# A change to a kernel

A Trainium2 kernel in raw Bass. Each change is traced through the code before it is run; then its result is given, and at the end why.

## The inputs

From the reference program:

~~~python
D_MODEL = 1024
BATCH = 1
SEQ = 256
DEPTH = 2
CHUNK = 64
GDN_HEADS = 4
GDN_DK = 128
GDN_DV = 128
CONV_WIDTH = 4
SWA_HEADS = 8
SWA_KV_HEADS = 2
SWA_DH = 64
SWA_WINDOW = 128
SWA_ROT_DIM = SWA_DH // 4
ROPE_THETA = 500000.0
RET_HEADS = 4
RET_DK = 256
RET_DV = 512
RET_THETA = 10000.0
FFN_DENSE = 2816
N_EXPERTS = 8
TOP_K = 2
FFN_EXPERT = 3584
ALPHA = (2.0 * DEPTH) ** 0.25
BETA = (8.0 * DEPTH) ** -0.25
LN_EPS = 1e-5
NORM_EPS = 1e-6
MASK_VALUE = -1e30
A_QK = GDN_HEADS * GDN_DK
A_V = GDN_HEADS * GDN_DV
B_Q = SWA_HEADS * SWA_DH
B_KV = SWA_KV_HEADS * SWA_DH
EVEN_WIDTHS = (2 * A_QK + A_V, A_V, GDN_HEADS, GDN_HEADS, B_Q, B_KV, B_KV)
EVEN_PROJ = 2 * A_QK + 2 * A_V + 2 * GDN_HEADS + B_Q + 2 * B_KV
D_MIX_EVEN = A_V + B_Q
RET_QK = RET_HEADS * RET_DK
RET_V = RET_HEADS * RET_DV
ODD_WIDTHS = (RET_QK, RET_QK, RET_V, RET_V)
ODD_PROJ = 2 * RET_QK + 2 * RET_V
kernel_name = "hybrid_gdn_swa_retention_moe_block"
~~~

The reference program's inputs, by name, type and shape:

~~~text
x: float32 [1, 256, 1024]
c: float32 [1, 1024]
positions: int32 [1, 256]
cond_w: float32 [2, 1024, 6144]
cond_b: float32 [2, 6144]
ln_w: float32 [2, 2, 1024]
ln_b: float32 [2, 2, 1024]
ev_w_in: float32 [1, 1024, 2824]
ev_conv_w: float32 [1, 4, 1536]
ev_a_log: float32 [1, 4]
ev_dt_bias: float32 [1, 4]
ev_gdn_norm_w: float32 [1, 128]
ev_sinks: float32 [1, 8]
ev_w_out: float32 [1, 1024, 1024]
ffn_w_up: float32 [1, 1024, 5632]
ffn_w_down: float32 [1, 2816, 1024]
od_w_in: float32 [1, 1024, 6144]
od_gn_w: float32 [1, 2048]
od_w_out: float32 [1, 2048, 1024]
moe_w_router: float32 [1, 1024, 8]
moe_b_router: float32 [1, 8]
moe_w_up: float32 [1, 8, 1024, 7168]
moe_w_down: float32 [1, 8, 3584, 1024]
~~~

## The kernel

This version passes the check below. Parts that the changes do not touch are left out, as marked.

~~~python
from contextlib import ExitStack
import numpy as np
import concourse.bass as bass
from concourse import mybir
ALU = mybir.AluOpType
ACT = mybir.ActivationFunctionType
AX = mybir.AxisListType
F32 = mybir.dt.float32
F32R = mybir.dt.float32r
I32 = mybir.dt.int32
P = 128
D = 1024
SEQ = 256
NT = SEQ // P
KC = D // P
CHUNK = 64
GH, GD = 4, 128
NTH = NT * GH
# ... lines 19 to 21 left out
SH, SKV, SD = 8, 2, 64
SG = SH // SKV
SROT = SD // 8
RH, RK, RV = 4, 256, 512
FFN = 2816
NE = 8
FFE = 3584
UNIT = 4096
# ... lines 30 to 47 left out
def constant_table():
# ... lines 49 to 75 left out
    parts["ret"] = ret.reshape(P, -1) * RK ** -0.5
    return parts
def psum_plan(plan):
# ... lines 79 to 82 left out
    for key in plan:
        if key[0] == "cond_rows":
            use(ROWS_BANK, *key)
            if key == ("cond_rows", len(COND_BATCHES) - 1):
                turn, shared = 0, 8
        else:
            use(turn % shared, *key)
            turn += 1
    return at, count
BY_TILE = (0, 2, 1, 3)
# ... lines 93 to 100 stand in the diff
MIX_COND = (6, 7, 8, 9)
END_COND = (((0, 10), (0, 11), (1, 0), (1, 1), (1, 2), (1, 3)), tuple((1, u) for u in range(4, 10)), ((1, 10), (1, 11)))
def stream_units():
    c = lambda l, *n: [("cond", l, i) for i in n]
    e = lambda *n: [("ev_in", i) for i in n]
    order = c(0, *FIRST_COND) + e(0) + c(0, 4) + e(1) + c(0, 5) + e(2, 5) + c(0, 6) + e(4)
    order += c(0, 7) + e(3) + c(0, 8, 9, 10, 11) + c(1, *range(N_COND))
    order += [("ev_out", 0), ("ev_out", 1)]
    order += [("ffn_up", i) for i in range(FFN // 256)] + [("ffn_down", i) for i in range(6)]
    for h in range(RH):
        order += [("od_qk", h), ("od_v", h), ("od_g", h)]
    order += [("od_out", i) for i in range(4)]
    return order
def unit_parts(key):
    return 2 if key == ("ffn_down", 5) else 4
def pe_order():
    o = [("cT",), ("cond_rows", 0)]
# ... lines 118 to 125 stand in the diff
    o += [("att_T", i) for i in range(3)]
    for l in range(1, N_LEVELS):
        o += [("ax", l, t) for t in range(NT)]
        o += [("score", b, v) for b in range(3) for v in range(SKV)] if l == 1 else []
        o += [("xax", l, t) for t in range(NT)] if l < N_LEVELS - 1 else []
        o += [("yay", l, t) for t in range(NT)]
        o += [("cond_rows", 1)] if l == ROWS_LEVEL else []
        o += [("cond", 0, u) for u in LEVEL_COND.get(l, ())]
    o += [("u", t) for t in range(NT)] + [("w", t) for t in range(NT)]
    o += [("prob_T", b, v) for b in range(3) for v in range(SKV)] + [("pv", t) for t in range(NT)]
    for n in range(4):
        o += ([("ws", n)] if n else []) + ([("kv", n)] if n < 3 else [])
    o += [("go", t) for t in range(NT)] + [("cond_rows", 2)]
# ... lines 139 to 184 left out
class Steps:
    def __init__(self, eng, sem):
        self.eng, self.sem, self.n, self.base = eng, sem, 0, None
    def do(self, ins):
        ins.then_inc(self.sem, 1)
        self.n += 1
        return self.n
    def wait(self, n=None):
        n = self.n if n is None else n
        self.eng.wait_ge(self.sem, n if self.base is None else self.base + n)
    def then(self, ins):
        self.do(ins)
        self.wait()
# ... lines 198 to 207 left out
def trunk(nc, x, c, positions, cond_w, cond_b, ln_w, ln_b, ev_w_in, ev_conv_w, ev_a_log, ev_dt_bias,
# ... lines 209 to 216 left out
    with ExitStack() as ctx:
        def sb(name, shape, dt=F32):
            return ctx.enter_context(nc.sbuf_tensor(name, shape, dt))
        S = {n: ctx.enter_context(nc.semaphore(n)) for n in SEMS}
# ... lines 221 to 232 left out
        cpart, off = {}, 0
# ... lines 234 to 236 left out
        ident, ones = cpart["ident"], cpart["ones"]
# ... lines 238 to 249 left out
        W_AT, LO_AT, OWN_AT, TRIG_AT = 2 * D, 2 * D + 2 * BUFS * PART, 4 * D + 2 * BUFS * PART, ARENA - 2 * NT * NFREQ
# ... lines 251 to 259 left out
        arena = sb("arena", [P, ARENA])
# ... lines 261 to 273 left out
        def over_all(a, n):
            return a.unsqueeze(1).broadcast_to([P, n, a.shape[-1]])
        def per_row(a, n):
            return a.unsqueeze(2).broadcast_to([P, a.shape[-1], n])
        low, tiny = carver(arena[:, OWN_AT:TRIG_AT]), carver(small)
        up = low
        conv_flat = low(NF * 259)
        conv_x = conv_flat.rearrange("p (c t) -> p c t", c=NF)
# ... lines 282 to 288 stand in the diff
        amask = up(2048)
        att_qk = up(NT, SH + SKV, SD)
        att_flat = att_qk.rearrange("p t h d -> p (t h d)")
        att_v, att_qT, att_kT = up(NT, SKV * SD), up(NT, SG, P), up(NT, P)
        th = lambda a: a.rearrange("p (n j) -> p n j", n=NTH)
        X, Y = th(norm[:, 0:1024]), th(norm[:, 1024:2048])
        amasks = [th(amask[:, 0:1024]), th(amask[:, 1024:2048])]
        g_rhs, b_rhs, wT, vn = amasks[0], amasks[1], kbT, amasks[0]
        conv_blocks = conv_y.rearrange("p c (t j) -> p (c t) j", t=NT)
        o_tok, o_sq, aD = conv_blocks[:, 0:8], conv_blocks[:, 8:16], conv_blocks[:, 16:24]
# ... lines 299 to 302 left out
        by_tile = lambda lo, t: conv_y[:, lo:lo + GH, t * P:(t + 1) * P]
        zs = mod[:, 0:1024].rearrange("p (t n) -> p t n", t=NT)
        qkT = th(mod[:, 1024:2048])
        state = arena[:, 0:W_AT].rearrange("p (n h j) -> p n h j", n=4, h=GH)
        scores = conv_flat[:, 0:3072].rearrange("p (b h k) -> p b h k", b=3, h=SH)
        ln_flat = ln[:, :, :].rearrange("p a n -> p (a n)")
        pT = [r.rearrange("p (h q) -> p h q", h=SH)
              for r in (ln_flat[:, 0:1024], ln_flat[:, 1024:2048], att_flat[:, 0:1024])]
        ang_take = carver(amask)
        ang = [ang_take(NT, NFREQ) for _ in range(4)]
        sin_t, cos_t = trig[:, 0], trig[:, 1]
        rope_take = carver(norm)
        rope_tmp = [rope_take(NT, SH + SKV, SROT) for _ in range(4)]
# ... lines 316 to 320 left out
        cond_row = tiny(2 * N_COND)
        conv_w = tiny(48)
        ab_w = tiny(KC, 8)
        gdnw = tiny(P)
        bias_rows = tiny(P)
        cT, eps_n, eps_ln = tiny(KC), tiny(1), tiny(1)
        posf = tiny(NT)
# ... lines 328 to 333 stand in the diff
        l2_col = low(2 * NTH)
        sinks, mx3, sm3, mx, es = low(SH), low(3, SH), low(3, SH), low(NT, SH), low(NT, SH)
        low = carver(arena[:, OWN_AT + 2 * FFN // P * SEQ:TRIG_AT])
        ff_s, ff_a = low(2, NT, 256), low(2, NT, 256)
        low = carver(arena[:, OWN_AT + 2 * RH * RV // P * SEQ:TRIG_AT])
        ret_d, gnw, r_qk, r_qT = low(RH, 2 * P), low(2, RV), low(NT, 2, RK), low(4, SEQ)
# ... lines 340 to 343 left out
        r_tmp = [masks(2, P) for _ in range(4)]
# ... lines 345 to 353 left out
        logit, eq1, eq2, key_, l2 = (mt(NT, NE) for _ in range(5))
        m1, m2, i1, i2, e12 = (mt(NT) for _ in range(5))
# ... lines 356 to 366 left out
        units, landed, last_in, before = {}, [0] * RING, [None] * RING, {}
# ... lines 368 to 375 left out
        part_no, used, split_order = {}, {}, []
# ... lines 377 to 409 left out
        def slot_part(eng, key):
            _, w = weights(eng, *key[:-1])
# ... lines 412 to 424 left out
        def to_fill(pe, *key):
            b, n = fills[key]
            if n:
                pe.wait_ge(bank_free[b], n)
            return banks[b], bank_full[b]
        def filled(eng, *key):
            b, n = fills[key]
            eng.wait_ge(bank_full[b], n + 1)
            return banks[b], bank_free[b]
        def taken(eng, *key):
            b, n = fills[key]
            eng.wait_ge(bank_free[b], n + 1)
# ... lines 437 to 477 left out
        def _(sp):
# ... lines 479 to 502 left out
            def load(s, views):
                to = ring[:, s * UNIT:(s + 1) * UNIT]
                if not isinstance(views, list):
                    views = [views]
                for i, view in enumerate(views):
                    if view.shape[2] == D:
                        part = to.rearrange("p (k n) -> p k n", n=D)[:, 0:view.shape[1]]
                    else:
                        part = to.rearrange("p (k n) -> p k n", k=KC)[:, :, 256 * i:256 * i + view.shape[2]]
                    sp.dma_start(part, view).then_inc(weights_in[s], 16)
# ... lines 513 to 515 left out
            for key in stream_units():
                s, _ = units[key]
# ... lines 518 to 520 left out
            def expert_unit(e, u, a):
                slot = a % RING
                to = ring[:, slot * UNIT:(slot + 1) * UNIT]
# ... lines 524 to 568 left out
        def _(pe):
            mm = nc.tensor.matmul
# ... lines 571 to 573 left out
            nc.tensor.transpose(bank[:, 0:KC], c_row, ident[0:KC, 0:KC]).then_inc(full, 1)
            rows_next = [0]
            def cond_rows(n=1):
                for l, u in cond_order[rows_next[0]:rows_next[0] + n]:
                    b = BATCH_OF[l, u]
                    bank, full = to_fill(pe, "cond_rows", b) if (l, u) == COND_BATCHES[b][0] else (banks[ROWS_BANK], None)
                    _, w = weights(pe, "cond", l, u)
                    w = w.rearrange("p (k n) -> p k n", k=KC)
                    col = N_COND * l + u
                    for k in range(KC):
                        j = k % 4
                        last = mm(bank[32 * j:32 * j + 32, :], zc[:, k, 31 - col:63 - col], w[:, k],
                                  start=(l, u) == COND_BATCHES[b][0] and k < 4, stop=False)
                    last.then_inc(S["cond_used"], 1)
                    if (l, u) == COND_BATCHES[b][-1]:
                        for j in range(4):
                            last = mm(bank[32 * j:32 * j + 2 * N_COND, j * P:(j + 1) * P], ident[0:96, j:96:4],
                                      bias_rows[0:96], start=False, stop=True)
                        last.then_inc(bank_full[ROWS_BANK], 1)
                rows_next[0] += n
            def cond(l, u):
# ... lines 595 to 597 left out
                col = N_COND * l + u
# ... lines 599 to 613 left out
            def h_ready(n):
                return lambda half, t: pe.wait_ge(S["h_ready"], 4 * n + (2 * t + half if n else 2 * half + t) + 1)
            def part(*key):
                sem, count = low_mark[key]
                pe.wait_ge(S[sem], count)
                return [part_buffer(key, i) for i in range(2)]
            def project(key, stage, n=512, steps=None, second=None, second_at=(0, 1)):
                outs = [to_fill(pe, *key, t) for t in range(NT)]
                for j, t in steps or [(j, t) for j in range(4) for t in range(NT)]:
# ... lines 623 to 627 left out
                    for k in range(2):
                        kk = 2 * j + k
# ... lines 630 to 657 left out
            nc.tensor.transpose(bank[:, 0:48], conv_rows, ident[0:48, 0:48]).then_inc(full, 1)
            turn(0, h_ready(0))
            pe.wait_ge(S["nw_lo"], 1)
            narrow("ab", ab_rows)
            for u in range(3):
                for j in range(4):
                    w = part("ev_in", u, j)
                    for i in range(4):
                        bank, full = to_fill(pe, "ev_in", u, i)
                        for k in range(2):
                            kk = 2 * j + k
                            last = three(bank[:, 0:SEQ], [a[:, k, i * P:(i + 1) * P] for a in w],
                                         [a[:, kk] for a in (hT_hi, hT_lo)], kk == 0, kk == KC - 1)
# ... lines 671 to 673 left out
                        last.then_inc(S["piece_used"], 1)
                if u < 2:
                    cond_rows()
            def norms():
                pe.wait_ge(S["squared"], 1)
                bank, full = to_fill(pe, "l2")
# ... lines 680 to 685 stand in the diff
                    bank, full = to_fill(pe, "l2_row", i)
                    mm(bank[:], ones, norm[:, 512 * i:512 * i + 512], start=True, stop=True).then_inc(full, 1)
            project(("ev_in", 5), 0, 256)
            cond_rows()
# ... lines 690 to 707 stand in the diff
                pe.wait_ge(S[ready], 1)
                for t in range(NT):
                    bank, full = to_fill(pe, name, t)
                    for h in range(GH):
                        last = nc.tensor.transpose(bank[:, h * P:(h + 1) * P], block_of(t, h), ident)
                    last.then_inc(full, 1)
            cond_rows()
            for name, other in (("kk", lambda t, h: kbT[:, GH * t + h]), ("qk", qT)):
                for t in range(NT):
                    if name == "kk":
                        taken(pe, "b_row", t)
                    bank, full = to_fill(pe, name, t)
# ... lines 720 to 726 stand in the diff
                for h in range(GH):
                    last = nc.tensor.transpose(bank[:, h * P:(h + 1) * P], Y[:, GH * t + h], ident)
                last.then_inc(full, 1)
            pe.wait_ge(S["rope_done"], 2)
            for t in range(NT):
                bank, full = to_fill(pe, "att_T", t)
                for g in range(SG):
                    last = nc.tensor.transpose(
                        bank[:, g * P:(g + 1) * P],
                        att_qk[:, t, 2 * g:2 * g + 2].rearrange("p h d -> p (h d)"), ident)
                last.then_inc(full, 1)
            bank, full = to_fill(pe, "att_T", 2)
            for t in range(NT):
                last = nc.tensor.transpose(
                    bank[:, t * P:(t + 1) * P], att_qk[:, t, SH:SH + SKV].rearrange("p h d -> p (h d)"), ident)
            last.then_inc(full, 1)
            cond_rows()
            def products(key, lhs, rhs):
                bank, full = to_fill(pe, *key)
# ... lines 746 to 832 left out
            pe.wait_ge(S["q_dec"], 2)
# ... lines 834 to 962 left out
            mm(bank[:, 2 * NE:3 * NE], ones, mask[1], start=False, stop=True).then_inc(full, 1)
# ... lines 964 to 979 left out
            def item(it, last_one=False):
# ... lines 981 to 990 left out
                for u in range(N_UP):
                    bank, full = item_to_fill(pe, it, "up", u)
                    for half in range(2):
                        w = piece(u, half, lambda a: a.rearrange("p (k n) -> p k n", k=KC // 2))
                        for k in range(KC // 2):
                            kk = KC // 2 * half + k
# ... lines 997 to 1052 left out
        def _(act):
# ... lines 1054 to 1062 left out
            f(c_row, c_row, ACT.Silu).then_inc(S["c_act"], 1)
            def cond(l, u):
                if l == 1:
                    if u < 4:
                        act.wait_ge(S["h_ready"], 4)
                    elif u < 10:
                        act.wait_ge(S["h_ready"], 8)
# ... lines 1070 to 1074 left out
            def copy(key, to, view=None, func=ACT.Copy, scale=1.0):
                bank, free = filled(act, *key)
                src = bank[:] if view is None else view(bank)
                f(to, src, func, scale=scale).then_inc(free, 1)
            def turned(stage, order=(0, 1, 2, 3)):
                for i in order:
                    half, t = i // 2, i % 2
                    bank, _ = filled(act, "hT", stage, i)
# ... lines 1083 to 1085 left out
            def split_to(end):
                for key in split_order[at[0]:end]:
                    n = part_no[key]
                    if n >= BUFS:
                        part_read(act, split_order[n - BUFS])
                    f(part_buffer(key, 0), slot_part(act, key), ACT.Copy).then_inc(S["w_hi"], 1)
                at[0] = max(at[0], end)
            def split_ahead(*key):
                split_to(parts_ahead(key))
            heads = lambda b: b[:].rearrange("p (h j) -> p h j", h=GH)
# ... lines 1096 to 1103 left out
            for i in range(2):
                act.wait_ge(S["angle_ready"], i + 1)
                f(trig[:, i], ang[i], ACT.Sin).then_inc(S["trig_ready"], 1)
# ... lines 1107 to 1112 left out
            f(g_a, g_a, ACT.Exp, scale=-1.0).then_inc(S["gate_exp"], 1)
            f(g_b, g_b, ACT.Exp).then_inc(S["gate_exp"], 1)
            f(alog, alog, ACT.Exp).then_inc(S["gate_exp"], 1)
            def rows(u):
                for i in range(4):
                    copy(("ev_in", u, i), conv_x[:, 4 * u + i, CONV_W - 1:], lambda b: b[:, 0:SEQ])
            def gate_rows(i, name):
                act.wait_ge(S["conv_done"], i + 1)
                f(conv_y[:, GH * i:GH * i + GH], conv_y[:, GH * i:GH * i + GH], ACT.Silu).then_inc(S[name], 1)
            def square_rows(i, name):
                act.wait_ge(S[name], 1)
                return f(norm[:, 1024 * i:1024 * i + 1024].rearrange("p (c t) -> p c t", c=GH),
                         conv_y[:, GH * i:GH * i + GH], ACT.Square)
            act.wait_ge(S["pads_zero"], 1)
            for u in range(2):
                split_ahead("ev_in", u)
                rows(u)
            split_to(part_no["ev_in", 5, 0] + 1)
            gate_rows(0, "q_act")
            split_to(part_no["ev_in", 5, 1] + 1)
            square_rows(0, "q_act")
            split_to(part_no["ev_in", 5, 2] + 1)
            rows(2)
            split_to(part_no["ev_in", 4, 0] + 1)
# ... lines 1137 to 1147 stand in the diff
            split_to(part_no["ev_in", 3, 2] + 1)
            for t in range(NT):
# ... lines 1150 to 1167 stand in the diff
                copy(("att_T", t), att_qT[:, t], heads)
            copy(("att_T", 2), att_kT, lambda b: b[:, 0:NT * P].rearrange("p (t j) -> p t j", t=NT))
            for l in range(1, N_LEVELS):
                for t in range(NT):
                    copy(("ax", l, t), AXs[:, GH * t:GH * t + GH], heads)
                if l > 2:
                    b = l - 3
                    act.wait_ge(S["score_sub"], b + 1)
                    f(scores[:, b], scores[:, b], ACT.Exp).then_inc(S["prob_exp"], 1)
# ... lines 1177 to 1181 left out
            f(es, es, ACT.Exp).then_inc(S["sink_exp"], 1)
            for t in range(NT):
                copy(("u", t), U[:, GH * t:GH * t + GH], heads)
            for t in range(NT):
                copy(("w", t), wT[:, GH * t:GH * t + GH], heads)
            for b in range(3):
                for v in range(SKV):
                    copy(("prob_T", b, v), pT[b][:, SG * v:SG * v + SG], heads)
            for t in range(NT):
                copy(("go", t), o_tok[:, GH * t:GH * t + GH], heads)
            for t in range(NT):
                act.wait_ge(S["ssq_ready"], t + 1)
                f(rstd_o[:, GH * t:GH * t + GH], ssq[:, GH * t:GH * t + GH], ACT.Sqrt, bias=eps_n,
                  scale=1.0 / GD).then_inc(S["o_rstd"], 1)
# ... lines 1196 to 1223 left out
            def ffn_turned(u):
                bank, _ = filled(act, "ffn_T", u)
                f(ffT_hi[:, 2 * u:2 * u + 2], bank[:].rearrange("p (j s) -> p j s", j=2), ACT.Copy) \
                    .then_inc(S["rows_hi"], 1)
            for u in range(FFN // 256):
                split_ahead("ffn_up", u)
                for t in range(NT):
                    if u >= 2:
                        taken(act, "ffn_up", u - 2, t)
                    bank, _ = filled(act, "ffn_up", u, t)
                    f(ff_s[:, u % 2, t], bank[:, 0:256], ACT.Silu).then_inc(S["ffn_silu"], 1)
# ... lines 1235 to 1239 left out
                    ffn_turned(FFN // 256 - 1)
            normalise(1, True)
            def turned_rows(g):
                for t in range(NT):
                    bank, _ = filled(act, "ret_yT", g, t)
                    f(yT_hi[:, 4 * g:4 * g + 4, t * P:(t + 1) * P], heads(bank), ACT.Copy).then_inc(S["rows_hi"], 1)
# ... lines 1246 to 1251 stand in the diff
                    if h >= 2:
                        filled(act, "ret_y", h - 2, NT - 1)
                    copy(("od_v", h, t), r_v[:, h % 2, t])
                for t in range(NT):
                    copy(("ret_T", h, t), r_qT[:, :, t * P:(t + 1) * P], heads)
                split_ahead("od_g", h)
                act.wait_ge(S["ln_done"], 2 * NT)
                for t in range(NT):
                    if h >= 2:
                        act.wait_ge(S["ret_y"], 2 * (h - 2) + NT)
                    copy(("od_g", h, t), r_g[:, h % 2, t], func=ACT.Silu)
# ... lines 1263 to 1279 left out
            f(e12, e12, ACT.Exp).then_inc(S["route_exp"], 1)
            for half in range(2):
                bank, _ = filled(act, "rows_T", half)
                f(heT_hi[:, 4 * half:4 * half + 4], heads(bank), ACT.Copy).then_inc(S["tok_hi"], 1)
            def take(it, key, to, func=ACT.Copy):
                bank, free = item_filled(act, it, *key)
                f(to, bank[:], func).then_inc(free, 1)
# ... lines 1287 to 1297 left out
            def item(it, first=False, earlier=None):
# ... lines 1299 to 1307 left out
                for u in range(N_UNITS):
# ... lines 1309 to 1318 left out
                    if 2 <= u <= N_UP and u % 2 == 0:
                        bank, _ = item_filled(act, it, "act_T", u // 2 - 1)
                        f(eT_hi[:, 2 * u - 4:2 * u], heads(bank), ACT.Copy).then_inc(S["act_hi"], 1)
                    if u == N_UP + 1:
# ... lines 1323 to 1326 left out
                        for half in range(2):
                            bank, _ = item_filled(act, it, "rows_T", half)
                            f(heT_hi[:, 4 * half:4 * half + 4], heads(bank), ACT.Copy).then_inc(S["tok_hi"], 1)
# ... lines 1330 to 1335 left out
        def _(dve):
            V = Steps(dve, S["dve_step"])
            tt, ts, stt = nc.vector.tensor_tensor, nc.vector.tensor_scalar, nc.vector.scalar_tensor_tensor
            quad = lambda a, t: a[:, GH * t:GH * t + GH]
            heads = lambda b: b[:].rearrange("p (h j) -> p h j", h=GH)
# ... lines 1341 to 1346 left out
            for j in (64, 96):
                V.wait()
                V.do(tt(cond_row, cond_row, ident[:, j:j + 2 * N_COND], ALU.add))
            V.wait()
            bank, free = filled(dve, "cT")
            nc.vector.tensor_copy(zc[:, :, 31], bank[:, 0:KC]).then_inc(free, 1)
            def turns():
# ... lines 1354 to 1358 left out
                V.wait()
# ... lines 1360 to 1368 left out
            def modulate(l, shift):
                for half in range(2):
# ... lines 1371 to 1376 left out
                    V.wait()
                    for t in range(NT):
                        tt(hs[:, t, cols], hs[:, t, cols], mod[:, a:a + 512], ALU.add).then_inc(S["h_ready"], 1)
            def turned(stage, order=(0, 1, 2, 3), first=0):
                for n, i in enumerate(order, first):
# ... lines 1382 to 1384 left out
                    to = (slice(None), slice(4 * half, 4 * half + 4), slice(t * P, (t + 1) * P))
                    tt(hT_lo[to], bank[:].rearrange("p (k s) -> p k s", k=4), hT_hi[to].bitcast(F32),
                       ALU.subtract).then_inc(free, 1)
            at = [0]
            def split_to(end):
                for key in split_order[at[0]:end]:
                    dve.wait_ge(S["w_hi"], part_no[key] + 1)
                    tt(part_buffer(key, 1), slot_part(dve, key), part_buffer(key, 0).bitcast(F32),
                       ALU.subtract).then_inc(S["w_lo"], 1)
                at[0] = max(at[0], end)
            def split_ahead(*key):
                split_to(parts_ahead(key))
            def rest(it, n, slot, buf):
                split(dve, "w_hi", it, n + 1)
                at = ring[:, slot * UNIT + (n % 2) * PIECE:slot * UNIT + (n % 2 + 1) * PIECE]
                tt(w_lo[:, buf], at, w_hi[:, buf].bitcast(F32), ALU.subtract).then_inc(S["w_lo"], 1)
            rows_n = [0]
            def rows_turned(key, to, view):
# ... lines 1403 to 1406 left out
                tt(lo, view(bank), hi.bitcast(F32), ALU.subtract).then_inc(free, 1)
            def residual(l, gate, key, t, halves=(0, 1)):
# ... lines 1409 to 1417 left out
                for half in halves:
# ... lines 1419 to 1421 left out
                    else:
                        V.wait()
                    V.do(stt(hs[:, t, cols], xs[:, t, cols], ALPHA, hs[:, t, cols], ALU.mult, ALU.add))
            def moments(t):
                V.wait()
                for k in range(2):
                    V.do(nc.vector.bn_stats(stats[:, t, k], hs[:, t, 512 * k:512 * k + 512]))
                V.wait()
# ... lines 1430 to 1440 left out
            def stage_end(stage, rest_of_residual, l, shift, part_left=None):
                def modulated(t):
# ... lines 1443 to 1449 left out
                    V.wait()
                    for half in range(2):
                        cols = slice(512 * half, 512 * half + 512)
                        tt(hs[:, t, cols], hs[:, t, cols], mod[:, a + 512 * half:a + 512 * half + 512], ALU.add) \
                            .then_inc(S["h_ready"], 1)
# ... lines 1455 to 1480 left out
            def narrow_lo(w, n):
                dve.wait_ge(S["nw_hi"], n)
                tt(nw_lo[:], w, nw_hi[:].bitcast(F32), ALU.subtract).then_inc(S["nw_lo"], 1)
# ... lines 1484 to 1495 left out
            stt(g_a, g_c, -1.0, g_c, ALU.mult, ALU.max).then_inc(S["gate_in"], 1)
            ts(as8(g_b), ab[:, :, GH:2 * GH], -1.0, 80.0, ALU.mult, ALU.min).then_inc(S["gate_in"], 1)
            def split_part(u, j):
                split_to(part_no["ev_in", u, j] + 1)
# ... lines 1500 to 1516 left out
            dve.wait_ge(S["trig_ready"], 2)
            tt(g_rhs, per_row(g_tok, P), over_all(cpart["upto"], NTH), ALU.mult).then_inc(S["g_rhs"], 1)
            split_part(1, 2)
            tt(b_rhs, per_row(beta, P), over_all(ident, NTH), ALU.mult).then_inc(S["b_rhs"], 1)
            taken(dve, "convT")
            def conv(i, j):
                if j == 0:
                    for u in range(4):
                        taken(dve, "ev_in", i, u)
                else:
                    V.wait()
                for ch in range(GH * i, GH * i + GH):
                    w = conv_w[:, j * NF + ch:j * NF + ch + 1]
                    if j == 0:
                        last = ts(conv_y[:, ch], conv_x[:, ch, 0:SEQ], w, None, ALU.mult)
                    else:
                        last = stt(conv_y[:, ch], conv_x[:, ch, j:j + SEQ], w, conv_y[:, ch], ALU.mult, ALU.add)
                    if (j, ch) != (CONV_W - 1, GH * i + GH - 1):
                        V.do(last)
                if j == CONV_W - 1:
                    last.then_inc(S["conv_done"], 1)
            for i, parts in enumerate((((1, 3), (2, 0), (2, 1), (2, 2)), ((2, 3), (5, 0), (5, 1), (5, 2)),
                                       ((5, 3), (4, 0), (4, 1), (4, 2)))):
                for j, (u, n) in enumerate(parts):
                    split_part(u, n)
# ... lines 1542 to 1573 stand in the diff
                V.then(nc.vector.tensor_reduce(quad(g_col, t), quad(dec, t), AX.X, ALU.add))
                for h in range(GH):
                    n = GH * t + h
                    last = stt(dec[:, n], bank[:, h * P:(h + 1) * P], g_col[:, n:n + 1], cpart["upto"],
                               ALU.subtract, ALU.mult)
# ... lines 1579 to 1609 stand in the diff
                    bank, free = filled(dve, "score", b, v)
                    stt(scores[:, b, SG * v:SG * v + SG], heads(bank), SD ** -0.5, over_all(mask, SG),
                        ALU.mult, ALU.add).then_inc(free, 1)
                    taken(dve, "score", b, v)
                V.then(nc.vector.tensor_reduce(mx3[:, b], scores[:, b], AX.X, ALU.max))
            def subtract_max(b):
                tt(scores[:, b], scores[:, b], per_row(mx[:, BLOCKS[b][0]], P), ALU.subtract).then_inc(S["score_sub"], 1)
            def attention(l):
                if l == 1:
                    block_scores(2)
                if l == 2:
# ... lines 1621 to 1624 left out
                    tt(es, over_all(sinks, NT), mx, ALU.subtract).then_inc(S["sink_sub"], 1)
# ... lines 1626 to 1629 left out
            for l in range(1, N_LEVELS):
                if l < N_LEVELS - 1:
                    for t in range(NT):
                        bank, free = filled(dve, "xax", l, t)
                        taken(dve, *(("xax", l - 1, t) if l > 1 else ("xt", t)))
                        tt(quad(X, t), quad(X, t), heads(bank), ALU.subtract).then_inc(free, 1)
                for t in range(NT):
# ... lines 1637 to 1641 left out
                    tt(quad(Y, t), quad(Y, t), heads(bank), ALU.subtract).then_inc(free, 1)
                attention(l)
            taken(dve, "u", 0)
            nc.vector.tensor_copy(vn[0:CHUNK, 0:GH], U[0:CHUNK, 0:GH]).then_inc(S["v_first"], 1)
# ... lines 1646 to 1649 left out
            V.wait()
# ... lines 1651 to 1653 left out
            V.then(nc.vector.reciprocal(es, es))
            for t in range(NT):
                bank, free = filled(dve, "pv", t)
                tt(om[:, t, GH * GD:].rearrange("p (h d) -> p h d", d=SD), bank[:].rearrange("p (h d) -> p h d", d=SD),
                   per_row(es[:, t], SD), ALU.mult).then_inc(free, 1)
            for n in range(4):
                t, rows = n // 2, slice(CHUNK * (n % 2), CHUNK * (n % 2) + CHUNK)
                if n:
                    bank, free = filled(dve, "ws", n)
                    taken(dve, "u", t)
                    tt(quad(vn[rows], t), quad(U[rows], t), heads(bank)[rows], ALU.subtract).then_inc(free, 1)
                if n < 3:
                    bank, free = filled(dve, "kv", n)
                    if n == 0:
                        nc.vector.tensor_copy(state[:, 1], heads(bank)).then_inc(free, 1)
                    else:
# ... lines 1670 to 1676 stand in the diff
                        last.then_inc(free, 1)
            for t in range(NT):
                taken(dve, "go", t)
                V.then(tt(quad(o_sq, t), quad(o_tok, t), quad(o_tok, t), ALU.mult))
                nc.vector.tensor_reduce(quad(ssq, t), quad(o_sq, t), AX.X, ALU.add).then_inc(S["ssq_ready"], 1)
            for t in range(NT):
                taken(dve, "pv", t)
                dve.wait_ge(S["o_rstd"], t + 1)
                V.then(nc.vector.reciprocal(quad(rstd_o, t), quad(rstd_o, t)))
                V.then(tt(quad(o_tok, t), quad(o_tok, t), per_row(quad(rstd_o, t), P), ALU.mult))
                dve.wait_ge(S["z_w"], t + 1)
                tt(om[:, t, 0:GH * GD].rearrange("p (h d) -> p h d", h=GH), quad(o_tok, t),
                   zs[:, t].rearrange("p (h d) -> p h d", h=GH), ALU.mult).then_inc(S["mix_ready"], 1)
            turned(1, (2, 3, 0, 1))
            split_to(part_no["ev_out", 0, 0] + BUFS)
# ... lines 1692 to 1694 left out
            split_to(part_no["ffn_up", 0, 1])
            stage_end(0, lambda t: residual(0, 2, lambda t, half: ("ev_out", half, t), t, (1,)), 0, 3, part_no["ffn_up", 0, 1])
# ... lines 1697 to 1719 left out
            def rotate(h):
                for t in range(NT):
                    bank, free = filled(dve, "od_qk", h, t)
                    x1, x2 = (bank[:].rearrange("p (a n) -> p a n", a=2)[:, :, i * P:(i + 1) * P] for i in range(2))
# ... lines 1724 to 1729 left out
                    tt(r_tmp[3], x1, tabs[1], ALU.mult).then_inc(free, 1)
# ... lines 1731 to 1735 left out
            def head_norm(g):
                for t in range(NT):
                    bank, _ = filled(dve, "ret_y", g, t)
                    V.then(nc.vector.bn_stats(stats[:, t, 0], bank[:]))
                    nc.vector.bn_aggr(aggr[:, t], stats[:, t, 0]).then_inc(S["ret_var"], 1)
                for t in range(NT):
                    dve.wait_ge(S["ret_rstd"], NT * g + t + 1)
                    V.then(nc.vector.reciprocal(rstd[:, t:t + 1], rstd[:, t:t + 1]))
# ... lines 1744 to 1746 left out
                    ts(r_y[:, t], bank[:], aggr[:, t, 0:1], rstd[:, t:t + 1], ALU.subtract, ALU.mult).then_inc(free, 1)
# ... lines 1748 to 1750 left out
            def turned_rows(g):
                for t in range(NT):
                    to = (slice(None), slice(4 * g, 4 * g + 4), slice(t * P, (t + 1) * P))
                    rows_turned(("ret_yT", g, t), (yT_hi[to], yT_lo[to]), heads)
            dve.wait_ge(S["ret_in"], 16)
            for h in range(RH):
# ... lines 1757 to 1762 stand in the diff
                    affines(1, (0,))
                split_ahead("od_g", h)
                if h == 0:
                    affines(1, (1,))
                bank, free = filled(dve, "ret_s", h)
                V.do(tt(r_s[:, 0:2 * P], bank[:, 0:2 * P], ret_d[:, h], ALU.mult))
# ... lines 1769 to 1781 left out
            tt(logit, bank[:, 0:NT * NE].rearrange("p (t e) -> p t e", t=NT), over_all(rb, NT), ALU.add).then_inc(free, 1)
            taken(dve, "router")
            iota8 = over_all(iota[:, 0:NE], NT)
# ... lines 1785 to 1793 left out
            tt(e12, m2, m1, ALU.subtract).then_inc(S["route_in"], 1)
# ... lines 1795 to 1799 left out
            def tokens_lo(half, bank_free_, count):
                bank, free = bank_free_
                dve.wait_ge(S["tok_hi"], count)
                to = slice(4 * half, 4 * half + 4)
                tt(heT_lo[:, to], heads(bank), heT_hi[:, to].bitcast(F32), ALU.subtract).then_inc(free, 1)
            V.wait()
# ... lines 1806 to 1814 left out
            V.wait()
# ... lines 1816 to 1829 left out
            V.wait()
# ... lines 1831 to 1836 left out
            stt(w12_kept, slot_f, float(P * LAST_ITEM), w12, ALU.is_lt, ALU.mult).then_inc(S["weighed_by"], 1)
# ... lines 1838 to 1843 left out
            V.wait()
# ... lines 1845 to 1847 left out
            def item(it, first=False, earlier=None):
# ... lines 1849 to 1854 left out
                for u in range(N_UNITS):
# ... lines 1856 to 1864 left out
                    if 2 <= u <= N_UP and u % 2 == 0:
                        dve.wait_ge(S["act_hi"], it * N_PAIRS + u // 2)
                        bank, free = item_filled(dve, it, "act_T", u // 2 - 1)
                        to = slice(2 * u - 4, 2 * u)
                        tt(eT_lo[:, to], heads(bank), eT_hi[:, to].bitcast(F32), ALU.subtract).then_inc(free, 1)
# ... lines 1870 to 1878 left out
            def make_hot(V):
# ... lines 1880 to 1882 left out
                V.wait()
# ... lines 1884 to 1921 left out
        def _(pool):
            tt = nc.gpsimd.tensor_tensor
            quad = lambda a, t: a[:, GH * t:GH * t + GH]
            G = Steps(pool, S["pool_step"])
            pool.dma_start(alog, ev_a_log.broadcast_to([P, GH])).then_inc(S["gates_in"], 16)
            pool.dma_start(dtb, ev_dt_bias.broadcast_to([P, GH])).then_inc(S["gates_in"], 16)
            pool.dma_start(sinks, ev_sinks.broadcast_to([P, SH])).then_inc(S["sinks_in"], 16)
            pool.dma_start(gdnw, ev_gdn_norm_w.broadcast_to([P, GD])).then_inc(S["gdnw_in"], 16)
            def load_ln(stage):
                for i, w in enumerate((ln_w, ln_b)):
                    pool.dma_start(ln[:, i], w[stage // 2, stage % 2:stage % 2 + 1, :].broadcast_to([P, D])) \
# ... lines 1933 to 1941 left out
                    G.then(tt(shift_h, shift_h, fold_tmp, ALU.add))
                    last = tt(scale_h, ln[:, 0, cols], scale_h, ALU.mult)
                    if half == 0:
                        G.do(last)
                last.then_inc(S["mod_ready"], 1)
            for i in range(2):
# ... lines 1948 to 1954 stand in the diff
                    if l == 0:
                        pool.wait_ge(S["trig_ready"], 2)
                        taken(pool, "kk", t)
                    elif l == 2:
                        pool.wait_ge(S["y0_ready"], t + 1)
                    elif l > 2:
                        filled(pool, "ax", l - 2, t)
                    tt(quad(amasks[l % 2], t), quad(aD, t), over_all(cpart["levels"][:, l * P:(l + 1) * P], GH),
# ... lines 1963 to 1965 left out
            for t in range(NT):
                taken(pool, "ev_in", 3, t)
                z = zs[:, t].rearrange("p (h d) -> p h d", h=GH)
                tt(z, z, over_all(gdnw, GH), ALU.mult).then_inc(S["z_w"], 1)
# ... lines 1970 to 1986 left out
            for h in range(RH):
# ... lines 1988 to 1994 left out
                if h == 0:
                    pool.wait_ge(S["h_ready"], 12)
                    pool.dma_start(late, consts[:, N_FIRST:N_FIRST + 2 * P]).then_inc(S["late_in"], 16)
                    pool.dma_start(rw, moe_w_router[0].rearrange("(k p) e -> p k e", p=P)).then_inc(S["router_in"], 16)
                    pool.dma_start(rb, moe_b_router.broadcast_to([P, NE])).then_inc(S["router_in"], 16)
# ... lines 2000 to 2038 left out
~~~

## The check

Each version is built for the chip and then run in the instruction-level simulator with its race detector on. The run must end, and the outputs must be finite and agree with the reference within bounds. A version can fail by a data race, a semaphore race, a deadlock, NaN or inf, wrong values, a read of memory that it has not written, or a refusal by the build. The simulator fills memory that was never written with NaN and refuses most reads of bytes that still belong to an earlier tile.

## Change 1, to the kernel above

~~~diff
--- before.py
+++ after.py
@@ -93,8 +93,8 @@
 FIRST_COND = (2, 0, 3, 1)
 ROWS_BANK = 7
 N_COND = 12
-COND_BATCHES = (tuple((0, u) for u in FIRST_COND), tuple((0, u) for u in range(4, N_COND)) + tuple((1, u) for u in range(3)),
-                tuple((1, u) for u in range(3, N_COND)))
+COND_BATCHES = (tuple((0, u) for u in FIRST_COND), tuple((0, u) for u in range(4, N_COND)) + tuple((1, u) for u in range(2)),
+                tuple((1, u) for u in range(2, N_COND)))
 BATCH_OF = {key: b for b, batch in enumerate(COND_BATCHES) for key in batch}
 ROWS_LEVEL = 1
 LEVEL_COND = {2: (4, 5)}
@@ -118,8 +118,9 @@
     o += [("cond", 0, u) for u in FIRST_COND] + [("convT",)] + [("hT", 0, i) for i in range(4)] + [("abT",), ("ab",)]
     o += [("ev_in", u, i) for u in range(3) for i in range(4)]
     o += [("ev_in", u, t) for u in (5, 4) for t in range(NT)] + [("l2",)]
+    o += [("g_row", t) for t in range(NT)] + [("g_after",)]
     o += [("ev_in", 3, t) for t in range(NT)] + [("l2_row", i) for i in range(4)]
-    o += [("g_row", t) for t in range(NT)] + [("b_row", t) for t in range(NT)] + [("g_after",)]
+    o += [("b_row", t) for t in range(NT)]
     o += [("k_tok", t) for t in range(NT)] + [("v_tok", t) for t in range(NT)]
     o += [("kk", t) for t in range(NT)] + [("qk", t) for t in range(NT)]
     o += [("xt", t) for t in range(NT)]
@@ -282,7 +283,8 @@
         conv_y = low(NF, SEQ)
         norm = sb("norm", [P, 2048])[:]
         part = carver(arena[:, W_AT:LO_AT])
-        U, AXs, eG, dec, kbT, kbg = (part(NTH, P) for _ in range(6))
+        U, AXs, kbT, kbg = (part(NTH, P) for _ in range(4))
+        dec = sb("dec", [P, NTH * P])[:].rearrange("p (n j) -> p n j", n=NTH)
         kdec = low(NTH, P)
         trig = carver(arena[:, TRIG_AT:])(2, NT, NFREQ)
         vb, qdT = up(NTH, P), up(NTH, P)
@@ -328,6 +330,7 @@
         beta, g_tok, g_col, e_after, bg, e_col, ssq, rstd_o = (tiny(NTH) for _ in range(8))
         ab = tiny(NT, 8)
         g_a, g_b, g_c, g_d = (tiny(NTH) for _ in range(4))
+        e_end = (g_a, g_d)
         alog, dtb = tiny(GH), tiny(GH)
         stats, aggr, rstd, shift_n = tiny(NT, 2, 6), tiny(NT, 2), tiny(NT), tiny(NT)
         fold_tmp = arena[:, TRIG_AT - 2 * KC * NE - 512:TRIG_AT - 2 * KC * NE]
@@ -680,6 +683,12 @@
                 for b in range(2 * NTH):
                     last = mm(bank[:, b:b + 1], norm[:, b * P:(b + 1) * P], ones[:, 0:1], start=True, stop=True)
                 last.then_inc(full, 1)
+                pe.wait_ge(S["g_rhs"], 1)
+                for t in range(NT):
+                    bank, full = to_fill(pe, "g_row", t)
+                    mm(bank[:], ones, g_rhs[:, GH * t:GH * t + GH], start=True, stop=True).then_inc(full, 1)
+                bank, full = to_fill(pe, "g_after")
+                mm(bank[:, 0:NTH], cpart["after"], g_tok, start=True, stop=True).then_inc(full, 1)
             def norm_rows():
                 for i in range(4):
                     pe.wait_ge(S["l2_diag"], i // 2 + 1)
@@ -690,18 +699,11 @@
             project(("ev_in", 4), 0, second=norms, second_at=(2, 0))
             cond_rows()
             project(("ev_in", 3), 0, second=norm_rows, second_at=(2, 0))
-            cond_rows(2)
-            pe.wait_ge(S["g_rhs"], 1)
-            for t in range(NT):
-                bank, full = to_fill(pe, "g_row", t)
-                mm(bank[:], ones, g_rhs[:, GH * t:GH * t + GH], start=True, stop=True).then_inc(full, 1)
             pe.wait_ge(S["b_rhs"], 1)
             for t in range(NT):
                 bank, full = to_fill(pe, "b_row", t)
                 mm(bank[:], ones, b_rhs[:, GH * t:GH * t + GH], start=True, stop=True).then_inc(full, 1)
             cond_rows()
-            bank, full = to_fill(pe, "g_after")
-            mm(bank[:, 0:NTH], cpart["after"], g_tok, start=True, stop=True).then_inc(full, 1)
             for i in range(4):
                 taken(pe, "l2_row", i)
             for name, block_of, ready in (("k_tok", kT, "k_act"), ("v_tok", vT, "v_act")):
@@ -720,7 +722,7 @@
                     for h in range(GH):
                         last = mm(bank[:, h * P:(h + 1) * P], kT(t, h), other(t, h), start=True, stop=True)
                     last.then_inc(full, 1)
-            cond_rows()
+            cond_rows(2)
             for t in range(NT):
                 pe.wait_ge(S["y0_ready"], t + 1)
                 bank, full = to_fill(pe, "xt", t)
@@ -1137,11 +1139,17 @@
             gate_rows(1, "k_act")
             split_to(part_no["ev_in", 4, 1] + 1)
             square_rows(1, "k_act").then_inc(S["squared"], 1)
-            split_to(part_no["ev_in", 4, 2] + 1)
             for t in range(NT):
                 bank, free = filled(act, "ev_in", 5, t)
                 f(att_qk[:, t, SH:], bank[:, 0:P].rearrange("p (h d) -> p h d", h=SKV), ACT.Copy).then_inc(S["k_raw"], 1)
                 f(att_v[:, t], bank[:, P:2 * P], ACT.Copy).then_inc(free, 1)
+            split_to(part_no["ev_in", 4, 3] + 1)
+            for t in range(NT):
+                bank, _ = filled(act, "g_row", t)
+                for n in range(2):
+                    f(e_end[n][:, GH * t:GH * t + GH], heads(bank)[:, :, CHUNK * (n + 1) - 1], ACT.Exp)
+                f(qdT[:, GH * t:GH * t + GH], heads(bank), ACT.Exp).then_inc(S["exp_row"], 1)
+            copy(("g_after",), e_after, lambda b: b[:, 0:NTH], ACT.Exp)
             split_to(part_no["ev_in", 3, 0] + 1)
             bank, free = filled(act, "l2")
             f(l2_col, bank[:, 0:2 * NTH], ACT.Sqrt, bias=eps_n).then_inc(free, 1)
@@ -1150,18 +1158,14 @@
                 copy(("ev_in", 4, t), att_qk[:, t, 0:SH].rearrange("p (g v) d -> p g v d", v=SKV),
                      lambda b: b[:].rearrange("p (v g d) -> p g v d", v=SKV, g=SG))
             split_ahead("ev_in", 3)
-            gate_rows(2, "v_act")
-            act.wait_ge(S["h_ready"], 4)
-            for t in range(NT):
-                copy(("ev_in", 3, t), zs[:, t], func=ACT.Silu)
-            for t in range(NT):
-                bank, _ = filled(act, "g_row", t)
-                f(eG[:, GH * t:GH * t + GH], heads(bank), ACT.Exp).then_inc(S["exp_row"], 1)
-            copy(("g_after",), e_after, lambda b: b[:, 0:NTH], ACT.Exp)
             for t in range(NT):
                 taken(act, "g_row", t)
                 f(dec[:, GH * t:GH * t + GH], dec[:, GH * t:GH * t + GH], ACT.Exp).then_inc(S["dec_exp"], 1)
             f(e_col, g_col, ACT.Exp).then_inc(S["e_col"], 1)
+            gate_rows(2, "v_act")
+            act.wait_ge(S["h_ready"], 4)
+            for t in range(NT):
+                copy(("ev_in", 3, t), zs[:, t], func=ACT.Silu)
             for t in range(NT):
                 copy(("xt", t), X[:, GH * t:GH * t + GH], heads)
             for t in range(NT):
@@ -1246,6 +1250,7 @@
             for h in range(RH):
                 split_ahead("od_qk", h)
                 if h:
+                    split_to(part_no["od_v", h, 3] + 1)
                     deviations("ret_var", "ret_rstd", NT * (h - 1), eps_n)
                 split_ahead("od_v", h)
                 for t in range(NT):
@@ -1542,32 +1547,7 @@
                     conv(i, j)
             split_part(4, 3)
             split_part(3, 0)
-            taken(dve, "l2")
-            V.then(nc.vector.reciprocal(l2_col, l2_col))
-            for i in range(2):
-                tt(norm[:, 1024 * i:1024 * i + 1024].rearrange("p (b j) -> p b j", b=NTH),
-                   per_row(l2_col[:, NTH * i:NTH * i + NTH], P), over_all(ident, NTH), ALU.mult).then_inc(S["l2_diag"], 1)
-                split_part(3, 1 + i)
-            split_part(3, 3)
-            for i in range(4):
-                bank, free = filled(dve, "l2_row", i)
-                y_i = conv_y[:, 2 * i:2 * i + 2]
-                stt(y_i, y_i, GD ** -0.5 if i < 2 else 1.0, bank[:].rearrange("p (c t) -> p c t", c=2),
-                    ALU.mult, ALU.mult).then_inc(free, 1)
-            for i in range(4):
-                taken(dve, "l2_row", i)
-            for t in range(NT):
-                taken(dve, "ev_in", 4, t)
-                taken(dve, "ev_in", 5, t)
-            dve.wait_ge(S["trig_ready"], 2)
-            col = lambda a: a[:, :, RK // 2:].unsqueeze(2).broadcast_to([P, NT, SH + SKV, SROT])
-            x1, x2 = att_qk[:, :, :, 0:SROT], att_qk[:, :, :, SROT:2 * SROT]
-            for to, a, b in ((0, x1, cos_t), (1, x2, sin_t), (2, x2, cos_t), (3, x1, sin_t)):
-                V.do(tt(rope_tmp[to], a, col(b), ALU.mult))
-            V.wait()
-            tt(x1, rope_tmp[0], rope_tmp[1], ALU.subtract).then_inc(S["rope_done"], 1)
-            tt(x2, rope_tmp[2], rope_tmp[3], ALU.add).then_inc(S["rope_done"], 1)
-            for t in range(NT):
+            def decays(t):
                 bank, free = filled(dve, "g_row", t)
                 dve.wait_ge(S["exp_row"], t + 1)
                 V.then(tt(quad(dec, t), heads(bank), over_all(ident, GH), ALU.mult))
@@ -1579,31 +1559,59 @@
                     if h < GH - 1:
                         V.do(last)
                 last.then_inc(free, 1)
-            for t in range(NT):
-                bank, free = filled(dve, "b_row", t)
-                tt(quad(kbT, t), by_tile(GH, t), heads(bank), ALU.mult).then_inc(free, 1)
+            decays(0)
+            taken(dve, "l2")
+            V.then(nc.vector.reciprocal(l2_col, l2_col))
+            for i in range(2):
+                tt(norm[:, 1024 * i:1024 * i + 1024].rearrange("p (b j) -> p b j", b=NTH),
+                   per_row(l2_col[:, NTH * i:NTH * i + NTH], P), over_all(ident, NTH), ALU.mult).then_inc(S["l2_diag"], 1)
+                split_part(3, 1 + i)
+            decays(1)
+            split_part(3, 3)
+            for i in range(4):
+                bank, free = filled(dve, "l2_row", i)
+                y_i = conv_y[:, 2 * i:2 * i + 2]
+                stt(y_i, y_i, GD ** -0.5 if i < 2 else 1.0, bank[:].rearrange("p (c t) -> p c t", c=2),
+                    ALU.mult, ALU.mult).then_inc(free, 1)
+            for i in range(4):
+                taken(dve, "l2_row", i)
+            for t in range(NT):
+                taken(dve, "ev_in", 4, t)
+                taken(dve, "ev_in", 5, t)
+            dve.wait_ge(S["trig_ready"], 2)
+            col = lambda a: a[:, :, RK // 2:].unsqueeze(2).broadcast_to([P, NT, SH + SKV, SROT])
+            x1, x2 = att_qk[:, :, :, 0:SROT], att_qk[:, :, :, SROT:2 * SROT]
+            for to, a, b in ((0, x1, cos_t), (1, x2, sin_t), (2, x2, cos_t), (3, x1, sin_t)):
+                V.do(tt(rope_tmp[to], a, col(b), ALU.mult))
+            V.wait()
+            tt(x1, rope_tmp[0], rope_tmp[1], ALU.subtract).then_inc(S["rope_done"], 1)
+            tt(x2, rope_tmp[2], rope_tmp[3], ALU.add).then_inc(S["rope_done"], 1)
             for t in range(NT):
                 dve.wait_ge(S["dec_exp"], t + 1)
                 V.do(tt(quad(dec, t), quad(dec, t), over_all(cpart["upto"], GH), ALU.mult))
             dve.wait_ge(S["e_col"], 1)
             V.then(tt(bg, beta, e_col, ALU.mult))
+            for t in range(NT):
+                bank, free = filled(dve, "b_row", t)
+                tt(quad(kbT, t), by_tile(GH, t), heads(bank), ALU.mult).then_inc(free, 1)
             taken(dve, "g_after")
             for t in range(NT):
                 bank, free = filled(dve, "k_tok", t)
                 V.do(tt(quad(kbg, t), heads(bank), per_row(quad(bg, t), P), ALU.mult))
                 tt(quad(kdec, t), heads(bank), per_row(quad(e_after, t), P), ALU.mult).then_inc(free, 1)
+            def decayed(name, to):
+                for t in range(NT):
+                    bank, free = filled(dve, name, t)
+                    tt(quad(to, t), heads(bank), quad(dec, t), ALU.mult).then_inc(free, 1)
+            filled(dve, "v_tok", NT - 1)
+            decayed("kk", aD)
             for t in range(NT):
                 bank, free = filled(dve, "v_tok", t)
                 tt(quad(vb, t), heads(bank), per_row(quad(beta, t), P), ALU.mult).then_inc(free, 1)
-            for name, to in (("kk", aD), ("qk", qkT)):
-                for t in range(NT):
-                    if name == "kk":
-                        filled(dve, "v_tok", NT - 1)
-                    bank, free = filled(dve, name, t)
-                    tt(quad(to, t), heads(bank), quad(dec, t), ALU.mult).then_inc(free, 1)
             for t in range(NT):
                 dve.wait_ge(S["level_mask"], t + 1)
                 tt(quad(Y, t), over_all(ident, GH), quad(amasks[0], t), ALU.subtract).then_inc(S["y0_ready"], 1)
+            decayed("qk", qkT)
             def block_scores(b):
                 mask = cpart["att_prev" if b == 1 else "att_own"]
                 for v in range(SKV):
@@ -1670,7 +1678,7 @@
                         taken(dve, "kv", n - 1)
                         for h in range(GH):
                             end = rows.stop - 1
-                            last = stt(state[:, n + 1, h], state[:, n, h], eG[:, GH * t + h, end:end + 1],
+                            last = stt(state[:, n + 1, h], state[:, n, h], e_end[n % 2][:, GH * t + h:GH * t + h + 1],
                                        bank[:, h * P:(h + 1) * P], ALU.mult, ALU.add)
                             if h < GH - 1:
                                 V.do(last)
@@ -1757,6 +1765,7 @@
                 split_ahead("od_qk", h)
                 rotate(h)
                 if h:
+                    split_to(part_no["od_v", h, 3] + 1)
                     head_norm(h - 1)
                 split_ahead("od_v", h)
                 if h == 0:
@@ -1948,7 +1957,7 @@
                 taken(pool, "l2_row", i)
             for t in range(NT):
                 pool.wait_ge(S["exp_row"], t + 1)
-                tt(quad(qdT, t), by_tile(0, t), quad(eG, t), ALU.mult).then_inc(S["q_dec"], 1)
+                tt(quad(qdT, t), by_tile(0, t), quad(qdT, t), ALU.mult).then_inc(S["q_dec"], 1)
             pool.wait_ge(S["gdnw_in"], 16)
             def level(l):
                 for t in range(NT):
~~~

### Trace

**Step 1. Hunks in order.**
- `COND_BATCHES`: unit (1,2) moves from batch 1 to batch 2 (bank 7).
- `pe_order`: `g_row` and `g_after` go before `ev_in 3`, so the rotation of shared banks changes.
- Memory: `part` carves four blocks instead of six; `dec` becomes its own [128,1024] fp32 tensor; `eG` goes.
- `e_end = (g_a, g_d)`.
- PE: the `g_row`/`g_after` matmuls move into `norms`; `cond_rows(2)` leaves the end of `ev_in 3`, and the call after `qk` becomes `cond_rows(2)`.
- ACT: exponentials of `g_row` move before `l2`; they write `e_end` and `qdT`; `dec_exp` and `e_col` come before `gate_rows(2)`.
- ACT and DVE: `split_to(od_v h 3)` precedes `deviations` and `head_norm`.
- DVE: `decays(0)` and `decays(1)` are spread; `kbT`, `vb`, `aD`, `Y`, `qkT` are reordered. The state update reads `e_end`.
- Pool: `qdT` is multiplied in place.

**Step 2. Do the row counts still close batch 1?** Old batch 1 has 8+3=11 units; new has 10. The printed calls between `ev_in` and the levels were 2+1+1+2+1+1+1+1=10 and are now 2+1+1+1+1+2+1=9. Both leave one unit for a left-out call near level 1. Batch 2 has 10 units instead of 9, issued in left-out lines. Their counts are not visible: `rows_next` slices clip at the end, so a call for all that remains would work, while exact fixed counts would leave one unit over. This stays open. The new member (1,2) sits in the same `END_COND` group as (1,3), already in batch 2, so its reader asks for no earlier data than before.

**Step 3. Does the PE program match the plan?** `project(("ev_in",4))` calls `to_fill` for both tiles, then at (2,0) runs `norms`: l2, g_row 0, g_row 1, g_after. Then come ev_in 3, l2_row 0..3, b_row, k_tok, v_tok. The plan lists exactly this.

With seven shared banks, as bank 7 being set aside suggests, number ev5_0=0, ev5_1=1, ev4=2,3, l2=4, g=5,6, g_after=7, ev3=8,9, l2_row=10..13, b=14,15, k=16,17, v=18,19, kk=20,21, qk=22,23, xt=24,25, att_T=26..28, ax=29,30. Reuses are seven apart: g_after takes ev5_0, ev3_1 takes ev4_0, l2_row 2 and 3 take g_row 0 and 1, b_row 0 takes g_after, b_row 1 takes ev3_0, xt1 takes v0, ax0 takes qk0.

**Step 4. Can PE stall in `norms`?** It needs `squared` (ACT, after part (4,1)), `g_rhs` (DVE, before the convolutions), the banks of ev_in 2 (freed by `rows(2)`) and ev5_0. ACT frees ev5_0 right after `squared`, before `split_to(4,3)`. ev_in 5 needs the low half of (5,3), which DVE makes at the first trip of i=2; that needs only the high half ACT emitted by `split_to(4,0)`. No loop.

ACT then splits through (4,3). Six 1024-word blocks fitted in `2*BUFS*PART`, and a part is 2x512=1024 words, so BUFS is at least 3. Part (4,3) needs at most (4,0) read, which PE passes before (2,0). This closes too.

**Step 5. ev_in 3 waits for ev4_0.** Both `to_fill` waits come before the first matmul. ev4_0 is freed by ACT after `split_to(3,2)`, which with three buffers needs (4,3) read. PE reads (4,3) in ev_in 4 once DVE has made its low half; `split_part(4,3)` stands before `decays(0)`. DVE's `split_part(3,0)` waits on ACT, whose preceding `g_row` work needs only `norms`. Then ACT's (3,3) needs (3,0) read, possible now that ev4_0 is free. The chain advances.

**Step 6. l2_row banks.** l2_row 2 needs `decays(0)`, l2_row 3 needs `decays(1)`. DVE runs both before `split_part(3,3)`, and `decays(1)` wants only g_row 1 and `exp_row` 2. PE, held at l2_row 3, is not needed by DVE before that. `split_part(3,1)` and `(3,2)` wait on ACT's `split_to(3,2)`, which closed in step 5.

**Step 7. Later banks.** b_row 1 needs the ACT copy of ev3_0. Before it ACT takes `g_row` (DVE has freed it), runs `e_col`, and waits `conv_done` 3 and `h_ready` 4. kk waits `taken b_row`; DVE makes `kbT` before its k_tok work. DVE then needs `filled v_tok 1`, with banks l2_row 1 and 2 free. xt1 needs v0, freed by `vb`, which precedes `Y`. ax0 needs qk0, freed by `decayed("qk")`; PE has issued qk before it waits on `y0_ready`. No cycle.

**Step 8. Is `dec` safe early?** DVE writes it while weight parts are live, but it no longer lies in `arena[W_AT:LO_AT]`. `kbT` at word 2048 and `kbg` at 3072 do. They are written after `b_row` and `k_tok` are filled; PE issues those after all of ev_in 3. The Trainium skill, "TensorE: Matmul & The Clock Gate", states that MATMULs complete in program order, so the buffer reads are over. The low-half writes are covered by PE's earlier waits on `w_lo`.

**Step 9. `qdT` early.** In the printed carving it follows `kdec` and `vb`, disjoint from `conv_y` and `amask`. Any early alias would stand in left-out lines. ACT writes it, then increments `exp_row`; Pool waits for that and for `l2_row` 0 and 1, multiplies in place and increments `q_dec`; PE waits 2. An equal-address elementwise operation is legal here.

**Step 10. `e_end`.** Shape: `heads(bank)[:, :, 63]` and `[..., 127]` are [128,4], stored at `4*t`. State n=1 reads `e_end[1]` column h (position 127, tile 0); n=2 reads `e_end[0]` column 4+h (position 63, tile 1). These equal the old `eG` entries. The two writes carry no increment, yet the following ACT instruction increments `exp_row`. ACT is strict FIFO by the skill's "PSUM — Partial Sum Buffer", and the printed `square_rows(0, "q_act")` is published the same way through `squared`. DVE waits `exp_row` 2 in `decays(1)`. Former gate readers of `g_a` and `g_d` come before `g_rhs` if nothing left out reads them later; PE waits for `g_rhs` before filling g_row, so ACT overwrites afterwards.

**Step 11. PSUM collisions on g_row.** ACT's three reads of tile t end with the `exp_row` increment, and DVE waits `exp_row` t+1 before touching the bank. `dec_exp` waits `g_row` taken. DVE's `upto` multiply waits `dec_exp`, and `V.then` on `bg` orders `dec` before kk.

**Step 12. `aD` before `vb`.** `aD` overlays the v channels that `v_tok` transposes. `filled(dve, "v_tok", NT - 1)` precedes `decayed("kk", aD)`. Pool overwrites `amasks[0]` after `taken kk`, after PE's g_row matmuls. `qkT` is only read later.

**Step 13. Retention splits.** For h=1..3, ACT and DVE split through od_v part 3 before working on ret_y h-1. With three buffers that needs PE to have read od_v part 0. A cycle exists only if PE demands ret_yT h-1 before od_v h; that order is left out. With eight banks, od_qk and od_v are four fills, which need not reach ret_y's banks.

**Step 14. Space.** `dec` adds 4096 bytes per partition; the arena total is not printed, so no sum can be formed.

**Step 15. Weighing.** No printed line yields a fault. Open risks are the retention order, the left-out count of batch 2, and space. The riskiest new access is ACT's early write of `qdT` and `e_end`, closed by PE's `pe.wait_ge(S["g_rhs"], 1)` and by `exp_row`. The forecast is a pass.

Verdict before the run: it passes the check (chance of passing: 77 in 100).

### Result

The version passed the check.

## Why change 1 passed

A near version deadlocked:

~~~text
DeadlockException: Deadlock detected!
simulate(): machine quiescent with 14 timeline(s) still parked — deadlock:
  Core 0: ACT waits for PE, PE waits for ACT.
  The program has branches, so an instruction said to be still to come may never run.
  Core 0: ACT is stuck at I-11015 (Activation, kernel.py:1080): bank_full3 (Sem210) is 4 and must be >= 5. PE I-1665 (Matmult, kernel.py:691) would add 1, but PE is stuck at it; 64 more instructions would add to it.
  Core 0: PE is stuck at I-1665 (Matmult, kernel.py:691): bank_free3 (Sem218) is 3 and must be >= 4. ACT I-11015 (Activation, kernel.py:1080) would add 1, but ACT is stuck at it; 65 more instructions would add to it.
[cut]
~~~

From that version to this one:

~~~diff
--- before.py
+++ after.py
@@ -1140,4 +1140,8 @@
             split_to(part_no["ev_in", 4, 1] + 1)
             square_rows(1, "k_act").then_inc(S["squared"], 1)
+            for t in range(NT):
+                bank, free = filled(act, "ev_in", 5, t)
+                f(att_qk[:, t, SH:], bank[:, 0:P].rearrange("p (h d) -> p h d", h=SKV), ACT.Copy).then_inc(S["k_raw"], 1)
+                f(att_v[:, t], bank[:, P:2 * P], ACT.Copy).then_inc(free, 1)
             split_to(part_no["ev_in", 4, 3] + 1)
             for t in range(NT):
@@ -1147,8 +1151,4 @@
                 f(qdT[:, GH * t:GH * t + GH], heads(bank), ACT.Exp).then_inc(S["exp_row"], 1)
             copy(("g_after",), e_after, lambda b: b[:, 0:NTH], ACT.Exp)
-            for t in range(NT):
-                bank, free = filled(act, "ev_in", 5, t)
-                f(att_qk[:, t, SH:], bank[:, 0:P].rearrange("p (h d) -> p h d", h=SKV), ACT.Copy).then_inc(S["k_raw"], 1)
-                f(att_v[:, t], bank[:, P:2 * P], ACT.Copy).then_inc(free, 1)
             split_to(part_no["ev_in", 3, 0] + 1)
             bank, free = filled(act, "l2")
~~~

The easiest place to break is the PSUM bank of `g_after`. Counting `pe_order` from `("cT",)` as turn 0, with seven shared banks (the count that fits the message), `ev_in 5, 0` is turn 24 and `g_after` is turn 31. Both fall on bank 3. Turns 3, 10, 17 and 24 use it earlier, so `g_after` waits for `bank_free3` 4 and its reader for `bank_full3` 5, exactly the numbers in the message.

In the near version ACT reaches `copy(("g_after",), e_after, ...)` before the `ev_in 5` copies. It waits for PE's matmul `mm(bank[:, 0:NTH], cpart["after"], g_tok, ...)`. PE waits in `to_fill` for the release of `ev_in 5, 0`, which is `f(att_v[:, t], bank[:, P:2 * P], ACT.Copy).then_inc(free, 1)`, still behind the stuck ACT instruction. The message names I-11015 as the next adder to `bank_free3`. That is only ACT's next increment of it in program order. The missing release is the later copy.

The passing version puts that copy right after `square_rows(1, "k_act").then_inc(S["squared"], 1)`, ahead of every wait on `g_row` or `g_after`. The rule comes from the code: a bank is refilled only after its previous reader's increment, and an engine's program order must not put that increment behind the refill's own reader.

On a chip. No chip run of this version is shown, and a pass in the simulator leaves that open.

The trace in hindsight. The forecast was right. Steps 3 and 4 decided it: "g_after takes ev5_0", and "ACT frees ev5_0 right after `squared`". The near run confirms that pairing. Step 15 ranked the early `qdT` and `e_end` writes as riskiest and did not name the bank reuse, though step 4 had closed it. The seven-bank count in step 3 was an assumption, and the semaphore values agree with it. Steps 2, 13 and 14 left doubts on left-out lines: the later batch-2 row calls, the retention order and the 4096 added bytes. The pass settles all three for the checker. Steps 9 and 10 also rested partly on unseen lines, about aliases of `qdT` and later readers of `g_a` and `g_d`; no race was reported.

To carry over. When fills in a rotating PSUM plan move earlier, number the turns and find each moved fill's previous occupant. Then check that the occupant's releasing copy precedes, in its engine's program, any wait on the new fill.
